# A change to a kernel

A Trainium2 kernel in raw Bass. Each change is traced through the code before it is run; then its result is given, and at the end why.

## The inputs

From the reference program:

~~~python
D_MODEL = 1024
BATCH = 1
SEQ = 512
DEPTH = 1
EPS = 1e-6
NEG_INF = -1e30
FORCE_SCORE = 1e4
N_BRANCH = 3
GMLP_WIDTH = 1024
GMLP_GROUPS = 4
GMLP_GROUP_DIM = GMLP_WIDTH // GMLP_GROUPS
GMLP_CHUNK = 128
NSA_HEADS = 16
NSA_KV_GROUPS = 4
NSA_HEAD_DIM = 64
NSA_HPG = NSA_HEADS // NSA_KV_GROUPS
NSA_Q_WIDTH = NSA_HEADS * NSA_HEAD_DIM
NSA_KV_WIDTH = NSA_KV_GROUPS * NSA_HEAD_DIM
CMP_BLOCK = 32
CMP_STRIDE = 16
CMP_HIDDEN = 256
SEL_BLOCK = 64
SEL_TOP_N = 16
WINDOW = 512
NSA_Q_CHUNK = 64
RNN_WIDTH = 1024
RNN_HEADS = 16
RNN_HEAD_DIM = RNN_WIDTH // RNN_HEADS
CONV_WIDTH = 4
LRU_C = 8.0
D_FF = -(-8 * D_MODEL // (3 * 256)) * 256
IN_SPLITS = (GMLP_WIDTH, GMLP_WIDTH, NSA_Q_WIDTH, 6 * NSA_KV_WIDTH, N_BRANCH * NSA_HEADS, RNN_WIDTH, RNN_WIDTH, N_BRANCH * D_MODEL)
D_IN = sum(IN_SPLITS)
DEPTH_2 = 2
HEAD_DIM = 64
N_HEADS_A = 8
N_HEADS_B = 8
N_KV_HEADS_B = 2
DILATED_BRANCHES = ((128, 1), (512, 4), (2048, 16))
WINDOW_B = 128
REL_BUCKETS = 32
RWKV_HEAD = 64
def setup_inputs(seed=0):
    out = dict(first_inputs(seed))
    for name, value in second_inputs(seed + 1).items():
        if name != "x":
            out[name + "_2"] = value
    return out
def setup_inputs(seed=0):
    import zlib
    import numpy as np
    out = dict(_drawn_inputs(seed))
    spreads = {}
    factors = {'gmlp_ln_b': 2.707,
     'nsa_pe_k': 8.0,
     'rnn_ba': 4.947,
     'rnn_bx': 3.595,
     'attn_sink_2': 8.0,
     'rk_gn_w_2': 2.744,
     'rk_gn_b_2': 6.57,
     'rk_w1_2': 6.127,
     'rk_w2_2': 5.954}
    for name, (base, spread) in spreads.items():
        noise = np.random.default_rng([zlib.crc32(name.encode()), seed]).standard_normal(out[name].shape)
        drawn = base * np.exp(spread * noise) if base else spread * noise
        out[name] = __import__('jax').numpy.asarray(drawn.astype(out[name].dtype))
    for name, factor in factors.items():
        out[name] = (out[name] * factor).astype(out[name].dtype)
    return out
~~~

## The kernel

This version passes the check below. Parts that the changes do not touch are left out, as marked.

~~~python
import math
import numpy as np
import concourse.bass as bass
from concourse import mybir
F32 = mybir.dt.float32
F32R = mybir.dt.float32r
BF16 = mybir.dt.bfloat16
ALU = mybir.AluOpType
ACT = mybir.ActivationFunctionType
AX = mybir.AxisListType
P = 128
S = 512
D = 1024
NB = D // P
QT = S // P
# ... lines 16 to 41 left out
GROUPS = (("w_v", "w_u", "w_q", "w_kv"), ("w_vt",), ("w_rg", "w_xr", "w_mb0", "w_mb1", "w_mb2", "w_o"),
          ("w_fi0", "w_fo0", "w_fi1", "w_fo1"), ("w_a2", "w_va"), ("w_ao",), ("w_m100", "w_m200", "w_m101", "w_m201"),
# ... lines 44 to 48 left out
STREAM += [("w_a2", 14 * 1024), ("w_va", 4096), ("w_ao", 8192)]
# ... lines 50 to 91 left out
    def at(self, *event):
        if self.counting:
            return self.values.get(event)
        return self.values[event]
# ... lines 96 to 98 left out
    def wait_ge(self, mark):
        if mark is None or self.signals.counting:
            return
        sem, value = mark
        if self.met.get(sem.name, 0) < value:
            self.met[sem.name] = value
            self.e.wait_ge(sem, value)
# ... lines 106 to 122 left out
def memory(nc, I, out):
    g = Core()
    g.I, g.out, g.sig = I, out, Signals(nc)
    g.at = g.sig.at
# ... lines 127 to 131 left out
    g.bank_of, g.bank_last, g.turn, g.rotating = {}, {}, 0, ROT
    def area(name, at, n, dtype=F32):
# ... lines 134 to 167 left out
    g.vec, at = {}, 0
# ... lines 169 to 180 left out
    L.hs = pair("h", W0, NB * S)
# ... lines 182 to 192 left out
    L.pre.nx, L.pre.out, L.pre.next_gain, L.pre.parts, L.pre.turned = "pre_mix", by_tokens(L.yB), L.yC[:, 0:2, :].rearrange(
        "p a b -> p (a b)"), L.hs, None
# ... lines 195 to 215 left out
    a = Shelf("compressed", W0 + 3 * NB * S + 4 * S, 4 * S)
    L.hid = a.take3(4, P)
    L.kc = a.take3(4, 2 * NCMP)
    L.w2 = a.take(4 * 64).rearrange("p (a b c) -> p a b c", a=2, b=2)
    a = Shelf("nsa_heads", SLOT0, 6 * UNIT)
    L.PT = [a.take(S) for _ in range(4)]
    late = [a.take(S) for _ in range(2)]
    L.PT += [a.take(S) for _ in range(2)] + [L.yC[:, j, :] for j in range(4, 8)] + late
    a.take(UNIT)
    L.PC = [a.take(S) for _ in range(2)]
    assert SPLIT0["w_rg"] % 3 == 0
    L.Pc = L.yC[:, 0:4, :].rearrange("p a b -> p (a b)")[:, 0:QT * 16 * NCMP].rearrange(
        "p (q h n) -> p q h n", q=QT, n=NCMP)
    a = Shelf("rglru", W1, END - W1)
    L.xc, L.ii = a.take3(NB, S), a.take3(NB, S)
    a.take(NB * S)
    L.rr, L.gl = three(x_area, S), L.yC
    gate_at = W1 + a.top
    L.bda, L.bdx = a.take3(NB, 64), a.take3(NB, 64)
    L.a2 = a.take(S)
    L.xs = [a.take(S + 3) for _ in range(2)]
    L.c8, L.hb = a.take(NB), a.take(2 * NB)
    L.sp_t = a.take3(6, NB)
    high = [area(f"y_hi{j}", at, NB * S, F32R) for j, at in enumerate((W1 + 2 * NB * S, W1))]
    low = [area(f"y_lo{j}", at, NB * S, F32R) for j, at in enumerate([W0 + c * NB * S for c in (2, 3, 4)] + [W1 + NB * S])]
    L.ys = [[high[c % 2], low[c]] for c in range(4)]
    L.mg = L.ii
    a = Shelf("merge", gate_at, 3 * S)
    L.gt, L.tt = [a.take(S) for _ in range(2)], a.take(S)
    F = Core()
    g.F = F
    F.hs = pair("ffn_h", W0, NB * S)
    F.prs = pair("ffn_p", W0 + 2 * NB * S, HFF * S)
    a = Shelf("ffn", W0 + 2 * NB * S + 2 * HFF * S, END - W0 - 2 * NB * S - 2 * HFF * S)
    F.sg, F.px = ([a.take(S) for _ in range(2)] for _ in range(2))
    ffn_out, ffn_gains = a.take3(QT, D), a.take(2 * D)
    A = Core()
    g.A = A
    A.hs = pair("attn_h", W0, NB * S)
    W2 = W0 + 2 * NB * S
    a = Shelf("attn", W2, 2 * NB * S + 6 * S + QT * S + QT * P + 16)
    A.qT, A.kT, A.kb = a.take3(NB, S), a.take3(4, S), a.take3(2, S)
    A.VA, A.VB = a.take3(QT, S), a.take3(QT, P)
    outs = W2 + a.top
    a.take(NB * S)
    A.sink, A.below = a.take(8), a.take(8)
# ... lines 262 to 267 stand in the diff
    A.nm = a.take(3 * 2 * 8 * QT).rearrange("p (n h c q) -> p n h c q", n=3, h=2, q=QT)
    a = Shelf("attn_in", W2B + 2 * QT * S, 3 * 1024 + 16 + S)
    A.oh, A.tab, A.bv, A.mask, A.vbT = a.take(1024), a.take(16), a.take(1024), a.take(1024), a.take(S)
    a = Shelf("attn_bias", W2B + 2 * QT * S + a.size, 6 * 896)
    A.BT = [a.take(896) for _ in range(6)]
    A.late_PT = [a.ap[:, j * S:(j + 1) * S] for j in range(8)]
    a = Shelf("attn_slots", SLOT0, 12 * S)
    A.PT += [a.take(S) for _ in range(12)]
    A.os = [area("attn_o_hi", outs, NB * S, F32R), area("attn_o_lo", W2, NB * S, F32R)]
    a = Shelf("attn_out", W2B, QT * D + 2 * D)
    attn_out, attn_gains = a.take3(QT, D), a.take(2 * D)
    g.M = []
    for layer in range(2):
        M = Core()
        g.M.append(M)
        at = W0 + layer * 2 * NB * S
        M.hs = pair(f"mlp{layer}_h", at, NB * S)
        M.hids = pair(f"mlp{layer}_p", at + 2 * NB * S, HMLP * S)
        a = Shelf(f"mlp{layer}", W0 if layer else W0 + 2 * NB * S + 2 * HMLP * S, 2 * NB * S)
        M.relu, M.square = ([a.take(S) for _ in range(2)] for _ in range(2))
        M.out, M.gains = a.take3(QT, D), a.take(2 * D)
    R = Core()
    g.R = R
    a = Shelf("rwkv", W0, 3 * NB * S + 4 * S)
    R.kv = a.take(2 * NB * S).rearrange("p (a b s) -> p a b s", a=2, s=S)
    R.rT = a.take3(NB, S)
    R.kT, R.vT = R.kv[:, 0], R.kv[:, 1]
    R.hT = R.vT
    R.lw, R.la = a.take(S), a.take(S)
    R.tg = a.take3(2, S)
    W3 = W0 + a.size
    R.mixes = [pair(f"mix{j}", W3 + 2 * j * NB * S, NB * S) for j in range(2)]
    a = Shelf("rwkv_in", W3 + 4 * NB * S, 48 + 3 * S)
    a.take(48)
    R.raw = [a.take(S) for _ in range(3)]
    R.small = pair("mix_small", W3 + 4 * NB * S + a.size, 3 * S)
    R.kept = three(x_area, S)
    a = Shelf("rwkv_own", W3 + 4 * NB * S + 48 + 3 * S + 2 * 3 * S, 48 + QT * P)
    R.own, R.scaled = a.take(48), a.take3(QT, P)
    R.diag = area("rwkv_diag", W0, 3 * len(ON_PE) * P).rearrange("p (k a f) -> p k a f", a=3, f=P)
    R.AR = [g.slots[(PIECE0["w_ro"] + (j + 1) % 3) % RING].rearrange("p (d c a t) -> p d c a t", d=2, a=2, t=CH) for j in range(3)]
    R.BR = [x_area[:, 2048 * j:2048 * (j + 1)].rearrange("p (a u t) -> p a u t", a=2, t=CH) for j in range(2)]
    a = Shelf("scan_a", SLOT0, 3 * UNIT)
    R.LK = a.take(2048).rearrange("p (a u t) -> p a u t", a=2, t=CH)
    R.X = a.take3(2 * NCH, CH)
# ... lines 313 to 355 left out
    L.t = outcome("merge", ("w_o",), NB, "pre_ffn", "w_fi0", by_tokens(L.yA), L.yB[:, 0:4, :].rearrange("p a b -> p (a b)"), F.hs,
                  stage="merge")
    F.t = outcome("ffn", ("w_fo0", "w_fo1"), HFF, "attn", "w_a2", ffn_out, ffn_gains, A.hs, F.sg, stage="ffn")
    A.t = outcome("attn_out", ("w_ao",), NB, "mlp0", "w_m100", attn_out, attn_gains, g.M[0].hs, stage="attn_out")
    M = g.M[0]
    M.t = outcome("mlp0_out", ("w_m200", "w_m201"), HMLP, "rwkv", "w_rr", M.out, M.gains, None, M.relu, R.hT)
    R.t = outcome("rwkv_out", ("w_ro",), NB, "mlp1", "w_m110", rwkv_out, rwkv_gains, g.M[1].hs, stage="rwkv_out")
# ... lines 363 to 365 left out
def cols(parts, k):
    return [p[:, k * S:(k + 1) * S] for p in parts]
def bank(g, pe, key, i=None):
    if i is None:
        i = g.turn % g.rotating
        g.turn += 1
# ... lines 372 to 376 left out
def filled(g, lane, key):
    lane.wait_ge(g.at("filled", key))
    return g.psum[g.bank_of[key]]
# ... lines 380 to 401 left out
def act_unit(g, act, s):
# ... lines 403 to 407 left out
    elif before_in_ring(s) >= 0:
# ... lines 409 to 418 left out
def gemm_steps(name, kt, blocks):
    last = GROUP_END[GROUP_OF[name]]
    for nb in blocks:
        late = []
        for n in range(nb * kt, (nb + 1) * kt):
            if n % 8 == 7 and SPLIT0[name] + n // 8 + 3 < last:
                if n < (nb + 1) * kt - 1:
                    yield "unit", SPLIT0[name] + n // 8 + 3
                else:
                    late = [("unit", SPLIT0[name] + n // 8 + 3)]
        yield "block", nb
        yield from late
def token_steps(name, sets):
    last = GROUP_END[GROUP_OF[name]]
    for n in range(sets):
        for k in range(1, NB, 2):
            s = SPLIT0[name] + (n * NB + k) // 2 + 3
            if k == NB - 1:
                for qt in range(QT):
                    yield "block", (n, qt)
            if s < last:
                yield "unit", s
def pe_gemm(g, pe, name, kt, blocks, part, ready, reads=False, after=None):
    for nb in blocks:
        key = (name, nb)
        ps = bank(g, pe, key)
        for k in range(kt):
            n = nb * kt + k
            s = SPLIT0[name] + n // 8
            hi, lo = (q[:, (n % 8) * P:(n % 8 + 1) * P] for q in halves(g, s))
            xh, xl = part(nb, k)
            pe.wait_ge(g.at("high", s))
            pe.wait_ge(g.at("low", s))
            for event in ready(nb, k):
                pe.wait_ge(g.at(*event))
            pe.e.matmul(ps[:, :], hi, xh, start=k == 0, stop=False, skip_group_check=True)
            pe.e.matmul(ps[:, :], hi, xl, start=False, stop=False, skip_group_check=True)
            m = pe.e.matmul(ps[:, :], lo, xh, start=False, stop=k == kt - 1, skip_group_check=True)
            if k == kt - 1:
                m.then_inc(*pe.up("pe_block", ("filled", key)))
            elif n % 8 == 7 or (reads and nb == blocks[-1]):
                m.then_inc(*pe.up("pe_part"))
            if n % 8 == 7:
                pe.mark("unit_read", s)
            if reads and nb == blocks[-1]:
# ... lines 464 to 470 stand in the diff
        else:
            banks = [g.psum[g.bank_of[(name, (0, qt))]] for qt in range(QT)]
        for k in range(0 if n else begun, NB):
            s = SPLIT0[name] + (n * NB + k) // 2
            hi, lo = (q[:, (k % 2) * 512:(k % 2) * 512 + 512] for q in halves(g, s))
            pe.wait_ge(g.at("high", s))
            pe.wait_ge(g.at("low", s))
            for qt, ps in enumerate(banks):
                for event in ready(k, qt):
                    pe.wait_ge(g.at(*event))
                xh, xl = (p[:, qt * P:(qt + 1) * P] for p in part(k))
                pe.e.matmul(ps[:, :], xh, hi, start=k == 0, stop=False, skip_group_check=True)
                pe.e.matmul(ps[:, :], xh, lo, start=False, stop=False, skip_group_check=True)
                m = pe.e.matmul(ps[:, :], xl, hi, start=False, stop=k == NB - 1, skip_group_check=True)
                if k == NB - 1:
                    m.then_inc(*pe.up("pe_block", ("filled", (name, (n, qt)))))
                elif k % 2 == 1 and qt == QT - 1:
# ... lines 488 to 493 stand in the diff
ON_PE = (4, 5, 6, 7)
def by_pe(c, k):
    return c == 0 and k in ON_PE
def out_steps(name, kt, last):
    for f in range(2 * kt):
        s = SPLIT0[name] + f // 2 + 3
        if f % 2 and s < GROUP_END[GROUP_OF[name]]:
            yield "unit", s
        if f == kt - 1 or (f == 2 * kt - 1 and not last):
            for q in range(QT):
                yield "block", (f // kt, q)
def seam_steps(name, kt):
    last = SPLIT0[name] + kt - 1
    apart = {kt - 6: last, kt - 4: last + 1, kt - 2: last + 2} if kt == NB else {kt - 3: last, kt + 1: last + 1, kt + 2: last + 2}
    for f in range(2 * kt - 8):
        s = SPLIT0[name] + f // 2 + 3
        if f % 2 and s < last:
            yield "unit", s
        if f in apart:
            yield "unit", apart[f]
        if f == kt - 1:
            for q in range(QT):
                yield "block", (0, q)
def half_of(n):
    return slice(n * 512, n * 512 + 512)
def pe_out_product(g, pe, ps, name, kt, n, k, q, part, ready, last):
    f = n * kt + k
    s = SPLIT0[name] + f // 2
    hi, lo = (w[:, half_of(f % 2)] for w in halves(g, s))
    xh, xl = (x[:, q * P:(q + 1) * P] for x in part(k))
    pe.wait_ge(g.at("high", s))
    pe.wait_ge(g.at("low", s))
    for event in ready(k):
        pe.wait_ge(g.at(*event))
    pe.e.matmul(ps[:, :], xh, hi, start=k == 0, stop=False, skip_group_check=True)
    pe.e.matmul(ps[:, :], xh, lo, start=False, stop=False, skip_group_check=True)
    m = pe.e.matmul(ps[:, :], xl, hi, start=False, stop=k == last, skip_group_check=True)
    if k == last:
        m.then_inc(*pe.up("pe_block", ("filled", (name, (n, q)))))
    elif f % 2 and q == QT - 1:
        m.then_inc(*pe.up("pe_part"))
    if f % 2 and q == QT - 1:
        pe.mark("unit_read", s)
def pe_seam_gemm(g, pe, name, kt, part, ready, t):
    banks = [bank(g, pe, (name, (0, q))) for q in range(QT)]
    for k in range(kt):
        for q in range(QT):
            pe_out_product(g, pe, banks[q], name, kt, 0, k, q, part, ready, kt - 1)
    banks = [bank(g, pe, (name, (1, q))) for q in range(QT)]
    for k in range(kt - 8):
        for q in range(QT):
            pe_out_product(g, pe, banks[q], name, kt, 1, k, q, part, ready, kt - 3)
    for q in range(QT):
        for k in (kt - 8, kt - 7, kt - 6, kt - 5, kt - 2, kt - 1, kt - 4, kt - 3):
            pe_out_product(g, pe, banks[q], name, kt, 1, k, q, part, ready, kt - 3)
# ... lines 549 to 551 left out
def pe_half_block(g, pe, t, nb, half):
    key, s, at = (t.next, nb), SPLIT0[t.next] + nb, 2 * P * half
# ... lines 554 to 556 left out
    for k in range(NB):
        hi, lo = (w[:, k * P:(k + 1) * P] for w in halves(g, s))
        xh, xl = (x[:, at:at + 2 * P] for x in cols(t.parts, k))
# ... lines 560 to 578 left out
def pe_out_gemm(g, pe, name, kt, part, ready, t=None):
    for n in range(2):
        banks = [bank(g, pe, (name, (n, q))) for q in range(QT)]
        late = LATE if t and n else 0
        for k, q in [(k, q) for k in range(kt - late) for q in range(QT)] + [(k, q) for q in range(QT) for k in range(kt - late, kt)]:
            if late and t.nx and q == QT - 1 and k in (kt - late + 2, kt - 1):
# ... lines 585 to 588 left out
            xh, xl = (x[:, q * P:(q + 1) * P] for x in part(k))
            pe.wait_ge(g.at("high", s))
            pe.wait_ge(g.at("low", s))
            for event in ready(k):
# ... lines 593 to 599 left out
            elif f % 2 and q == QT - 1:
# ... lines 601 to 642 left out
def turned_part(t, part, q, c):
    return part.rearrange("p (k t) -> p k t", t=S)[:, 4 * c:4 * c + 4, q * P:(q + 1) * P]
def act_turned(g, act, t, q, columns=(0, 1)):
    if t.turned is not None:
        for c in range(2):
            drain_copy(g, act, ("turned", t.nx, q, c), t.turned[:, 4 * c:4 * c + 4, q * P:(q + 1) * P], turned_block(g, act, t, q, c),
# ... lines 649 to 656 left out
def turned_events(nx, k):
    return [(part, (nx, q, k // 4)) for q in range(QT) for part in ("part_high", "part_low")]
# ... lines 659 to 676 left out
def act_out(g, act, t):
# ... lines 678 to 683 left out
    for q in range(QT):
        act_out_square(g, act, t, 1, q)
        act_out_root(g, act, t, q)
        if not t.nx:
            continue
# ... lines 689 to 733 left out
def dve_seam(g, dve, t, steps):
    for what, i in steps:
        if what == "unit":
            low_unit(g, dve, i)
        elif t.junk:
# ... lines 739 to 754 left out
def dve_out(g, dve, t):
    for what, i in out_steps(t.last, t.kt, True):
        if what == "unit":
            low_unit(g, dve, i)
        elif t.junk:
# ... lines 760 to 787 left out
def first_part_copies(g, lane, t):
    for what, i in out_steps(t.weights[0], t.kt, False):
        if what == "unit":
            act_unit(g, lane, i) if lane.name == "act" else low_unit(g, lane, i)
        elif turns(i[1]) == lane.name:
            key = (t.weights[0], i)
            drain_copy(g, lane, key, t.out[:, i[1], half_of(i[0])], filled(g, lane, key)[:, :], ("first_part", t.name, *i))
def high_part(g, act, key, src, part):
    act.e.activation(part[0], src, ACT.Copy).then_inc(*act.up("act_part_high", ("part_high", key)))
def low_part(g, lane, key, src, part):
    lane.wait_ge(g.at("part_high", key))
    lane.e.tensor_tensor(part[1], src, part[0].bitcast(F32), ALU.subtract).then_inc(
# ... lines 800 to 802 left out
def drain_copy(g, lane, key, dst, src, *events, last=True):
    events = events + ((("drained", key),) if last else ())
    if lane.name == "act":
        return lane.e.activation(dst, src, ACT.Copy).then_inc(*lane.up("act_drained", *events))
    return lane.e.tensor_copy(dst, src).then_inc(*lane.up("dve_drained", *events))
def turns(nb):
    return "act" if nb % 2 else "dve"
def part_of(parts):
    return lambda nb, k: cols(parts, k)
def pe_first_products(g, pe, q):
# ... lines 813 to 816 left out
    for part in ("part_high", "part_low"):
        pe.wait_ge(g.at(part, ("pre_mix", q, 0)))
    for k in range(2):
        hi, lo = (w[:, half_of(k)] for w in halves(g, s))
        xh, xl = (x[:, q * P:(q + 1) * P] for x in cols(L.hs, k))
# ... lines 822 to 825 left out
def pe_front(g, pe):
# ... lines 827 to 829 left out
    g.turn += 2 * QT
# ... lines 831 to 833 left out
    pe_token_gemm(g, pe, "w_v", 2, lambda k: cols(L.hs, k), lambda k, q: [(part, ("pre_mix", q, k // 4)) for part in ("part_high", "part_low")],
                  begun=2)
    pe.wait_ge(g.at("consts"))
    pe.wait_ge(g.at("bdm"))
    pe_gemm(g, pe, "w_u", NB, range(NB), part_of(L.hs), lambda nb, k: ())
# ... lines 839 to 847 left out
def act_front(g, act):
# ... lines 849 to 865 left out
    for what, i in token_steps("w_v", 2):
        if what == "unit":
            act_unit(g, act, i)
            continue
        half, qt = i
# ... lines 871 to 873 left out
    for what, i in gemm_steps("w_u", NB, range(NB)):
        if what == "unit":
            act_unit(g, act, i)
            continue
# ... lines 878 to 888 left out
def dve_front(g, dve):
# ... lines 890 to 909 left out
        for qt in range(QT):
# ... lines 911 to 917 left out
    for qt in range(QT):
        dve.e.tensor_scalar(L.V[:, qt, :], L.V[:, qt, :], st[:, qt, 0:1], None, ALU.subtract).then_inc(
            *dve.up("dve_ln", ("centred", qt)))
    for what, i in gemm_steps("w_u", NB, range(NB)):
        if what == "unit":
            low_unit(g, dve, i)
            continue
# ... lines 925 to 944 left out
    L, I = g.L1, g.I
# ... lines 946 to 959 left out
def pe_nsa_in(g, pe):
    L = g.L1
    pe_gemm(g, pe, "w_q", NB, range(NB), part_of(L.hs), lambda nb, k: ())
    pe_gemm(g, pe, "w_kv", NB, range(7), part_of(L.hs), lambda nb, k: ())
# ... lines 964 to 966 left out
    for k in range(NB):
        xh, xl = cols(L.hs, k)
# ... lines 969 to 973 left out
    pe_gemm(g, pe, "w_kv", NB, range(7, 8), part_of(L.hs), lambda nb, k: ())
    ps = bank(g, pe, "gates_t")
    pe.wait_ge(g.at("drained", "gates"))
    for qt in range(QT):
# ... lines 978 to 993 left out
def act_nsa_in(g, act):
    L = g.L1
    fence(g, act, "front")
    for what, i in gemm_steps("w_q", NB, range(NB)):
        if what == "unit":
            act_unit(g, act, i)
        elif turns(i) == "act":
# ... lines 1001 to 1006 left out
    for what, i in gemm_steps("w_kv", NB, range(8)):
        if what == "unit":
            act_unit(g, act, i)
        elif turns(i) == "act":
            for n, (dst, src) in enumerate(kv_parts(L, i, filled(g, act, ("w_kv", i)))):
                drain_copy(g, act, ("w_kv", i), dst, src, last=n == 3)
# ... lines 1013 to 1016 left out
def dve_nsa_in(g, dve):
    L = g.L1
    fence(g, dve, "front")
    for what, i in gemm_steps("w_q", NB, range(NB)):
        if what == "unit":
            low_unit(g, dve, i)
        elif turns(i) == "dve":
# ... lines 1024 to 1026 left out
    for what, i in gemm_steps("w_kv", NB, range(8)):
        if what == "unit":
            low_unit(g, dve, i)
        elif turns(i) == "dve":
            for n, (dst, src) in enumerate(kv_parts(L, i, filled(g, dve, ("w_kv", i)))):
                drain_copy(g, dve, ("w_kv", i), dst, src, last=n == 3)
            if i == 6:
                drain_copy(g, dve, "gates", L.gT[0:48, :], filled(g, dve, "gates")[0:48, :])
    end(g, dve, "nsa_in")
def pool_nsa_in(g, pool):
    L, I = g.L1, g.I
# ... lines 1038 to 1056 left out
def pe_compress(g, pe):
# ... lines 1058 to 1091 left out
    for qt in range(QT):
# ... lines 1093 to 1097 left out
    pe_token_gemm(g, pe, "w_vt", 1, lambda k: cols(L.hs, k), lambda k, q: ())
    for i in range(3):
        pe_nsa_scores(g, pe, 1, i)
def act_compress(g, act):
# ... lines 1102 to 1113 left out
    for qt in range(QT):
        act.wait_ge(g.at("cmp_shifted", qt))
        act.e.activation(L.Pc[:, qt], L.Pc[:, qt], ACT.Exp).then_inc(*act.up("act_cmp_exp", ("cmp_exp", qt)))
    for qt in (1, 3):
        key = ("w_vt", (0, qt))
        drain_copy(g, act, key, L.VV[:, qt, :], filled(g, act, key)[:, :])
# ... lines 1120 to 1122 left out
def dve_compress(g, dve):
# ... lines 1124 to 1127 left out
    drain_copy(g, dve, "kc", L.kc[0:64, :, 0:NCMP], keys, last=False)
    drain_copy(g, dve, "kc", L.kc[64:128, :, NCMP:2 * NCMP], keys, ("kc_ready",))
    for i in range(3):
        dve_nsa_maxima(g, dve, 0, i)
    drain_copy(g, dve, "vc", L.vcS[0:NCMP, :, :], filled(g, dve, "vc")[0:NCMP, 0:256].rearrange("p (a b) -> p a b", b=64), ("vc_ready",))
    dve.wait_ge(g.at("cneg_loaded"))
    for qt in range(QT):
# ... lines 1135 to 1139 left out
    for qt in range(QT):
# ... lines 1141 to 1150 left out
    for qt in range(QT):
        dve_compress_weights(g, dve, qt)
    for qt in (0, 2):
        key = ("w_vt", (0, qt))
        drain_copy(g, dve, key, L.VV[:, qt, :], filled(g, dve, key)[:, :])
# ... lines 1156 to 1176 left out
    at = 0
# ... lines 1178 to 1200 left out
    key = nsa_split(m)
# ... lines 1202 to 1204 left out
    key = nsa_split(m)
    if key:
        low_part(g, dve, key, *nsa_operand(g, key))
def pe_nsa_scores(g, pe, n, i):
# ... lines 1209 to 1215 left out
    for qt, at in score_blocks(i):
# ... lines 1217 to 1219 left out
    for qt, at in score_blocks(i):
        w = (qt + 1) * P
        if hh >= 2:
# ... lines 1223 to 1227 left out
            continue
# ... lines 1229 to 1236 left out
        for kt, at in weight_blocks(i):
# ... lines 1238 to 1247 left out
    for kt, at in weight_blocks(i):
# ... lines 1249 to 1258 left out
        for qt in range(QT):
# ... lines 1260 to 1271 left out
    for qt in range(QT):
# ... lines 1273 to 1297 left out
        for qt, at in score_blocks(i):
# ... lines 1299 to 1301 left out
def pt_copy(g, lane, n, i, par):
# ... lines 1303 to 1305 left out
    key = ("pt", n, i, par)
    drain_copy(g, lane, key, pt_slot(g, n, i, par)[:, 0:w], filled(g, lane, key)[:, 0:w], key)
def cpt_copy(g, lane, hh, par):
    if hh:
        lane.wait_ge(g.at("cpt_read", hh - 1))
    key = ("cpt", hh, par)
    drain_copy(g, lane, key, g.L1.PC[par][0:NCMP, :], filled(g, lane, key)[0:NCMP, :], key)
def act_nsa(g, act):
    L = g.L1
    for n, (hh, br) in enumerate(NSA_JOBS):
# ... lines 1316 to 1318 left out
        for i in range(3):
# ... lines 1320 to 1328 left out
            if br == 0 and hh and i == 1:
                drain_copy(g, act, ("o", hh - 1), L.yB[:, hh - 1, :], filled(g, act, ("o", hh - 1))[:, :])
        act_nsa_split(g, act, n + 4)
    act_unit(g, act, first_units("w_rg")[1])
    drain_copy(g, act, ("o", NB - 1), L.yB[:, NB - 1, :], filled(g, act, ("o", NB - 1))[:, :])
# ... lines 1334 to 1339 left out
        for qt, at in score_blocks(i):
# ... lines 1341 to 1354 left out
    for qt in range(2):
# ... lines 1356 to 1386 left out
        for qt in (3, 2):
# ... lines 1388 to 1402 left out
def pe_rglru(g, pe):
# ... lines 1404 to 1407 left out
    g.rotating, g.turn = ROT, HEADS_ROT
    pe_gemm(g, pe, "w_rg", NB, range(NB), part_of(L.hs), lambda nb, k: ())
    pe_gemm(g, pe, "w_xr", NB, range(NB), part_of(L.hs), lambda nb, k: (), after=after)
# ... lines 1411 to 1416 left out
        at = j * NB + nb
# ... lines 1418 to 1431 left out
def act_rglru(g, act):
# ... lines 1433 to 1437 left out
    for what, i in gemm_steps("w_rg", NB, range(NB)):
        if what == "unit":
            act_unit(g, act, i)
            continue
        act.e.activation(L.gl[:, i, :], filled(g, act, ("w_rg", i))[:, :], ACT.Gelu_apprx_tanh).then_inc(
            *act.up("act_rg", ("rg", i), ("drained", ("w_rg", i))))
        high_part(g, act, ("y", 0, i), L.yA[:, i, :], cols(L.ys[0], i))
    act.wait_ge(g.at("xs_zero"))
    for what, i in gemm_steps("w_xr", NB, range(NB)):
        if what == "unit":
            act_unit(g, act, i)
            continue
# ... lines 1450 to 1517 left out
def dve_rglru(g, dve):
# ... lines 1519 to 1523 left out
    for what, i in gemm_steps("w_rg", NB, range(NB)):
        if what == "unit":
            low_unit(g, dve, i)
            continue
        low_part(g, dve, ("y", 0, i), L.yA[:, i, :], cols(L.ys[0], i))
    for what, i in gemm_steps("w_xr", NB, range(NB)):
        if what == "unit":
            low_unit(g, dve, i)
            continue
# ... lines 1533 to 1549 left out
    L, I = g.L1, g.I
# ... lines 1551 to 1558 left out
def pe_merge(g, pe):
# ... lines 1560 to 1563 left out
    for c in range(3):
        name = f"w_mb{c}"
        pe_gemm(g, pe, name, NB, range(2 * NB), lambda nb, k: cols(L.ys[c] if nb % 2 else L.hs, k),
                lambda nb, k: split_events(("y", c, k)) if nb % 2 else (), reads=True, after=None if c else after)
    pe_seam_gemm(g, pe, "w_o", NB, lambda k: cols(L.ys[3], k), lambda k: split_events(("y", 3, k)), L.t)
# ... lines 1569 to 1574 left out
def act_branch(g, act, c, k):
# ... lines 1576 to 1583 left out
    high_part(g, act, ("y", c, k), branch(g, c)[:, k, :], cols(g.L1.ys[c], k))
# ... lines 1585 to 1587 left out
    key = (f"w_mb{c}", 2 * n)
    act.e.activation(g.L1.gt[n % 2], filled(g, act, key)[:, :], ACT.Sigmoid).then_inc(*act.up("act_gate", ("gate", c, n), ("drained", key)))
def act_merge(g, act):
    L = g.L1
    for c in range(3):
        for what, i in gemm_steps(f"w_mb{c}", NB, range(2 * NB)):
            if what == "unit":
                act_unit(g, act, i)
                continue
# ... lines 1597 to 1612 left out
    key = (f"w_mb{c}", 2 * n + 1)
# ... lines 1614 to 1623 left out
def dve_branch(g, dve, c, k):
    low_part(g, dve, ("y", c, k), branch(g, c)[:, k, :], cols(g.L1.ys[c], k))
def dve_merge(g, dve):
    L = g.L1
    scans = {2: (0, 1, 2), 3: (3,), 4: (4, 5), 6: (6, 7)}
    for c in range(3):
        for what, i in gemm_steps(f"w_mb{c}", NB, range(2 * NB)):
            if what == "unit":
                low_unit(g, dve, i)
                continue
            if c == 0 and i == 1:
# ... lines 1635 to 1637 left out
                continue
# ... lines 1639 to 1658 left out
def pe_ffn(g, pe):
    F = g.F
    pe_gemm(g, pe, "w_fi0", NB, range(3, 2 * HFF), part_of(F.hs), lambda nb, k: ())
    pe_out_gemm(g, pe, "w_fo0", HFF, lambda k: cols(F.prs, k), lambda k: split_events(("ffn", 0, k)))
    pe.mark("ffn_read", 0)
    pe_gemm(g, pe, "w_fi1", NB, range(2 * HFF), part_of(F.hs), lambda nb, k: ())
    pe_seam_gemm(g, pe, "w_fo1", HFF, lambda k: cols(F.prs, k), lambda k: split_events(("ffn", 1, k)), F.t)
def act_ffn(g, act):
    F = g.F
    fence(g, act, "merge")
    for j in range(2):
        name = f"w_fi{j}"
        for what, i in gemm_steps(name, NB, range(2 * HFF)):
# ... lines 1672 to 1674 left out
            elif i % 2 == 0:
# ... lines 1676 to 1679 left out
            else:
# ... lines 1681 to 1683 left out
                high_part(g, act, ("ffn", j, nb), F.px[nb % 2], cols(F.prs, nb))
# ... lines 1685 to 1688 left out
def dve_ffn(g, dve):
    F = g.F
    fence(g, dve, "merge")
    for j in range(2):
        name = f"w_fi{j}"
        for what, i in gemm_steps(name, NB, range(2 * HFF)):
            nb = i // 2
            if what == "unit":
                low_unit(g, dve, i)
            elif i % 2 == 1:
                ps = filled(g, dve, (name, i))
                dve.wait_ge(g.at("silu", j, nb))
                if nb >= 2 or j:
                    before = (j, nb - 2) if nb >= 2 else (j - 1, HFF - 2 + (nb + HFF) % 2)
                    for event in split_events(("ffn",) + before):
                        dve.wait_ge(g.at(*event))
                dve.e.tensor_tensor(F.px[nb % 2], ps[:, :], F.sg[nb % 2], ALU.mult).then_inc(
                    *dve.up("dve_drained", ("drained", (name, i)), ("product", j, nb), ("silu_read", j, nb)))
                low_part(g, dve, ("ffn", j, nb), F.px[nb % 2], cols(F.prs, nb))
        if j == 0:
            first_part_copies(g, dve, F.t)
    dve_seam(g, dve, F.t, seam_steps("w_fo1", HFF))
    end(g, dve, "ffn")
def pool_ffn(g, pool):
    F = g.F
    fence(g, pool, "merge")
    pool_gains(g, pool, F.t)
    pool_out(g, pool, F.t)
    end(g, pool, "ffn")
def pe_attn_in(g, pe):
    A = g.A
    def after(nb):
        if nb == 4:
            pe.wait_ge(g.at("table_loaded"))
            for half in range(2):
                ps = bank(g, pe, ("bv", half))
                pe.e.matmul(ps[0:16, :], A.tab[0:32, :], A.oh[0:32, half * 512:half * 512 + 512], start=True, stop=True,
                            skip_group_check=True).then_inc(*pe.up("pe_bias", ("filled", ("bv", half))))
    pe_gemm(g, pe, "w_a2", NB, range(3, 14), part_of(A.hs), lambda nb, k: (), after=after)
    g.turn = 1
    for nb in range(13):
        pe.wait_ge(g.at("drained", ("w_a2", nb)))
    for i in range(QT):
        pe_attn_scores(g, pe, 0, i)
    ps = bank(g, pe, "vb")
    pe.wait_ge(g.at("drained", ("w_a2", 13)))
# ... lines 1735 to 1743 stand in the diff
    A = g.A
    fence(g, act, "ffn")
    for what, i in gemm_steps("w_a2", NB, range(14)):
        if what == "unit":
            act_unit(g, act, i)
        elif turns(i) == "act":
            ps = filled(g, act, ("w_a2", i))
            if i < 8:
                act.e.activation(A.qT[:, i, :], ps[:, :], ACT.Copy, scale=0.125).then_inc(
                    *act.up("act_drained", ("drained", ("w_a2", i))))
            else:
                drain_copy(g, act, ("w_a2", i), A.kT[:, i - 8, :] if i < 12 else A.vbT, ps[:, :])
    for i in range(QT):
        act_attn_exps(g, act, 0, i)
# ... lines 1758 to 1767 stand in the diff
    fence(g, dve, "ffn")
    for what, i in gemm_steps("w_a2", NB, range(14)):
        if what == "unit":
            low_unit(g, dve, i)
        elif i == 5:
            dve_attn_rows(g, dve)
        elif turns(i) == "dve":
            ps = filled(g, dve, ("w_a2", i))
            if i < 8:
                dve.e.tensor_scalar(A.qT[:, i, :], ps[:, :], 0.125, None, ALU.mult).then_inc(
                    *dve.up("dve_drained", ("drained", ("w_a2", i))))
                continue
            if i < 12:
                drain_copy(g, dve, ("w_a2", i), A.kT[:, i - 8, :], ps[:, :])
                continue
            for gi in range(2):
                for c in range(2):
                    drain_copy(g, dve, ("w_a2", i), A.kb[64 * c:64 * c + 64, gi, :], ps[64 * gi:64 * gi + 64, :],
                               last=gi == 1 and c == 1)
    for i in range(QT):
        dve_attn_scores(g, dve, 0, i)
    drain_copy(g, dve, "vb", A.VB, filled(g, dve, "vb")[:, :].rearrange("p (a b) -> p a b", b=P))
    for what, i in token_steps("w_va", 1):
        if what == "unit":
            low_unit(g, dve, i)
# ... lines 1793 to 1803 stand in the diff
    dve.wait_ge(g.at("table_loaded"))
    dve.e.tensor_scalar(A.below, A.sink, -1.0, None, ALU.mult).then_inc(*dve.up("dve_sink"))
    for half in range(2):
        at = half_of(half)
        ps = filled(g, dve, ("bv", half))
        dve.e.tensor_tensor(A.bv[0:16, at], ps[0:16, :], A.mask[0:16, at], ALU.add).then_inc(
            *dve.up("dve_drained", ("drained", ("bv", half)), ("bv",)))
def pool_attn_in(g, pool):
    A, I = g.A, g.I
    fence(g, pool, "ffn")
    for dst, src in ((A.oh[0:32, :], I["onehot"][:, :]), (A.tab[0:32, :], I["rel_table"][:, :]), (A.mask[0:16, :], I["distance"][:, :]),
                     (A.sink, I["sink"][0, :].partition_broadcast(P))):
        pool.e.dma_start(dst, src).then_inc(*pool.up("table_landed", ("table_loaded",), by=16))
    pool.wait_ge(g.at("bv"))
    pool.e.dma_start(I["scratch"][:, :], A.bv[0:16, :]).then_inc(*pool.up("bv_landed", ("bv_stored",), by=16))
    pool.wait_ge(g.at("bv_stored"))
    pool.wait_ge(g.at("unit_read", SPLIT0["w_a2"] + 1))
    for n in range(3):
        pool_attn_bias(g, pool, n)
    end(g, pool, "attn_in")
def keys(n, qt):
    return (0, S) if n < 4 else (max(0, (qt - 1) * P), min(S, (qt + 2) * P))
def queries(n, kt):
    qs = [qt for qt in range(QT) if keys(n, qt)[0] <= kt * P < keys(n, qt)[1]]
    return qs, qs[0] * P, (qs[-1] + 1) * P
def attn_sets(n):
    return ((0,), (1,), (2,), (3,)) if n < 4 else ((0, 3), (1,), (2,))
def attn_blocks(n, i):
    return side_by_side(attn_sets(n)[i], lambda q: keys(n, q)[1] - keys(n, q)[0]) if i < len(attn_sets(n)) else ()
def attn_slot(g, n, i, par):
    late = (n - NB + 2) * 6 + 2 * i + par - 4
    return g.A.late_PT[late] if late >= 0 else g.A.PT[(8 * n + 2 * i + par) % ATT_SLOTS]
def pe_attn_scores(g, pe, n, i):
    A = g.A
    if not attn_blocks(n, i):
        return
    K = A.kT[:, n, :] if n < 4 else A.kb[:, (n - 4) // 2, :]
    banks = [bank(g, pe, ("ascore", n, i, par)) for par in range(2)]
    for qt, at in attn_blocks(n, i):
        a0, a1 = keys(n, qt)
        for par, ps in enumerate(banks):
            rows = slice(64 * par, 64 * par + 64)
            m = pe.e.matmul(ps[:, at:at + a1 - a0], A.qT[rows, n, qt * P:(qt + 1) * P], K[rows, a0:a1], start=at == 0, stop=True,
                            skip_group_check=True)
    m.then_inc(*pe.up("pe_score", ("filled", ("ascore", n, i, 0)), ("filled", ("ascore", n, i, 1))))
def pe_attn_transposes(g, pe, n, i):
    for par in range(2):
        ps = bank(g, pe, ("apt", n, i, par))
        for kt, at in attn_blocks(n, i):
            for j, qt in enumerate(queries(n, kt)[0]):
                m = pe.e.transpose(ps[:, at + j * P:at + (j + 1) * P], g.A.Pb[2 * (n % 3) + par][:, qt, kt * P:(kt + 1) * P], g.ident)
        m.then_inc(*pe.up("pe_pt", ("filled", ("apt", n, i, par))))
    if i == len(attn_sets(n)) - 1:
# ... lines 1857 to 1862 stand in the diff
        _, a0, a1 = queries(n, kt)
        for par in range(2):
            V = A.VA[:, kt, (2 * n + par) * 64:(2 * n + par) * 64 + 64] if n < 4 else A.VB[:, kt, (n - 4) // 2 * 64:(n - 4) // 2 * 64 + 64]
            m = pe.e.matmul(o[64 * par:64 * par + 64, a0:a1], V, attn_slot(g, n, i, par)[:, at:at + a1 - a0], start=kt == 0, stop=False,
# ... lines 1867 to 1874 stand in the diff
        pe.wait_ge(g.at("aweights_high", n))
        o, sets = bank(g, pe, ("ao", n), 6 + n % 2), len(attn_sets(n))
        for i in range(QT):
            if i < sets:
                pe_attn_transposes(g, pe, n, i)
            if n + 2 < NB:
                pe_attn_scores(g, pe, n + 2, i)
            if 0 < i <= sets:
                pe_attn_values(g, pe, n, i - 1, o)
        if sets == QT:
            pe_attn_values(g, pe, n, QT - 1, o)
        pe.mark("filled", ("ao", n))
    end(g, pe, "attn")
def act_attn_exps(g, act, n, i):
    A = g.A
    m = A.nm[:, n % 3]
    for qt, _ in attn_blocks(n, i):
        a0, a1 = keys(n, qt)
        for par in range(2):
            pb = A.Pb[2 * (n % 3) + par][:, qt, a0:a1]
            act.wait_ge(g.at("amaximum", n, i))
            act.e.activation(pb, pb, ACT.Exp, bias=m[:, par, 1, qt:qt + 1], accum_out=m[:, par, 2, qt:qt + 1]).then_inc(
                *act.up("act_exp", ("aexp", n)))
    if n >= 4 and i == 2:
        for par in range(2):
            h = 2 * (n - 4) + par
            act.e.activation(m[:, par, 3, :], m[:, par, 1, :], ACT.Exp, bias=A.sink[:, h:h + 1]).then_inc(*act.up("act_exp", ("aexp", n)))
def apt_copy(g, lane, n, i, par):
    if n >= 2:
        lane.wait_ge(g.at("apt_read", n - 2, min(i, len(attn_sets(n - 2)) - 1)))
    if n >= NB - 2:
        for m in range(NB - 3, NB):
            lane.wait_ge(g.at("bias_read", m))
    key = ("apt", n, i, par)
    w = sum(keys(n, kt)[1] - keys(n, kt)[0] for kt in attn_sets(n)[i])
    drain_copy(g, lane, key, attn_slot(g, n, i, par)[:, 0:w], filled(g, lane, key)[:, 0:w], key)
def attn_part(g, lane, n):
    return ("w_ao", n), filled(g, lane, ("ao", n))[:, :], cols(g.A.os, n)
def dve_attn_low(g, dve, n):
    low_part(g, dve, *attn_part(g, dve, n))
    dve.mark("drained", ("ao", n))
def act_attn(g, act):
    A = g.A
    for n in range(NB):
        for i in range(QT):
            for par in range(2 if i < len(attn_sets(n)) - 1 else 1 if i == len(attn_sets(n)) - 1 else 0):
                apt_copy(g, act, n, i, par)
            if i and n + 2 < NB:
                act_attn_exps(g, act, n + 2, i - 1)
            elif 0 < n < NB - 1:
                act_attn_exps(g, act, n + 1, QT - 1)
# ... lines 1926 to 1933 left out
def dve_attn_scores(g, dve, n, i):
    A = g.A
    for par in range(2):
        for qt, at in attn_blocks(n, i):
            a0, a1 = keys(n, qt)
            w, off = a1 - a0, 384 - qt * P + a0
            ps = filled(g, dve, ("ascore", n, i, par))
            dve.wait_ge(g.at("bias", n, par))
            if n >= 3:
                dve.wait_ge(g.at("aweights_read", n - 3))
            events = (("drained", ("ascore", n, i, par)), ("bias_read", n)) if qt == attn_sets(n)[i][-1] else ()
            dve.e.tensor_tensor_reduce(A.Pb[2 * (n % 3) + par][:, qt, a0:a1], ps[:, at:at + w],
                                       A.BT[2 * (n % 3) + par][:, 896 - off - w:896 - off][:, ::-1], 1.0, -3e38, ALU.add, ALU.max,
                                       A.nm[:, n % 3, par, 0, qt:qt + 1]).then_inc(*dve.up("dve_biased", *events))
    if attn_blocks(n, i):
        qs = attn_sets(n)[i]
        m = A.nm[:, n % 3, :, :, qs[0]::3][:, :, :, 0:len(qs)]
        dve.wait_ge(dve.newest)
        if n < 4:
            dve.e.tensor_scalar(m[:, :, 1], m[:, :, 0], -1.0, None, ALU.mult).then_inc(*dve.up("dve_maximum", ("amaximum", n, i)))
        else:
            below = A.below[:, 2 * (n - 4):2 * (n - 4) + 2].unsqueeze(2).broadcast_to((P, 2, len(qs)))
            dve.e.scalar_tensor_tensor(m[:, :, 1], m[:, :, 0], -1.0, below, ALU.mult, ALU.min).then_inc(
                *dve.up("dve_maximum", ("amaximum", n, i)))
def dve_attn_factors(g, dve, n):
    A = g.A
# ... lines 1960 to 1967 left out
    A = g.A
# ... lines 1969 to 1971 left out
def dve_attn(g, dve):
    for n in range(NB):
        sets = len(attn_sets(n))
        soon = {0: (0, 1), 1: (2,)} if n >= 3 else {0: (0,), 1: (1,), 2: (2,)}
        for i in range(QT):
# ... lines 1977 to 1980 left out
            if i == sets - 1:
                apt_copy(g, dve, n, i, 1)
            if n + 2 < NB:
                dve_attn_scores(g, dve, n + 2, i)
# ... lines 1985 to 2004 left out
    A = g.A
# ... lines 2006 to 2014 left out
def pe_attn_out(g, pe):
    A = g.A
    g.rotating = ROT
    pe_seam_gemm(g, pe, "w_ao", NB, lambda k: cols(A.os, k), lambda k: split_events(("w_ao", k)), A.t)
def act_attn_out(g, act):
    A = g.A
# ... lines 2021 to 2024 left out
    A = g.A
# ... lines 2026 to 2034 left out
def pe_mlp(g, pe, layer):
    M = g.M[layer]
    for j in range(2):
        pe_gemm(g, pe, f"w_m1{layer}{j}", NB, range(0 if j else 3, HMLP), part_of(M.hs), lambda nb, k: ())
        pe_out_gemm(g, pe, f"w_m2{layer}{j}", HMLP, lambda k: cols(M.hids, k), lambda k: split_events(("hid", layer, j, k)),
# ... lines 2040 to 2042 left out
def act_mlp(g, act, layer):
    M, nm = g.M[layer], f"mlp{layer}"
    fence(g, act, MLP_AFTER[layer])
    for j in range(2):
        name = f"w_m1{layer}{j}"
        for what, i in gemm_steps(name, NB, range(HMLP)):
            if what == "unit":
                act_unit(g, act, i)
                continue
# ... lines 2052 to 2058 left out
            high_part(g, act, ("hid", layer, j, i), M.square[i % 2], cols(M.hids, i))
# ... lines 2060 to 2074 left out
def dve_mlp(g, dve, layer):
# ... lines 2076 to 2079 left out
    for j in range(2):
        name = f"w_m1{layer}{j}"
        for what, i in gemm_steps(name, NB, range(HMLP)):
            if what == "unit":
                low_unit(g, dve, i)
                continue
# ... lines 2086 to 2091 left out
            low_part(g, dve, ("hid", layer, j, i), x, cols(M.hids, i))
# ... lines 2093 to 2119 left out
def mix_parts(g, c, k):
    return cols(g.R.mixes[WIDE[c][1]], k) if c in WIDE else cols(g.R.small, k % 3)
# ... lines 2122 to 2125 left out
def pe_side_gemm(g, pe, name, blocks, part, ready, after=None):
    banks = [bank(g, pe, (name, nb)) for nb in blocks]
    for k in range(NB):
        for nb, ps in zip(blocks, banks):
            hi, lo = (q[:, k * P:(k + 1) * P] for q in halves(g, SPLIT0[name] + nb))
            xh, xl = part(k)
            pe.wait_ge(g.at("high", SPLIT0[name] + nb))
            pe.wait_ge(g.at("low", SPLIT0[name] + nb))
            for event in ready(k):
# ... lines 2135 to 2140 left out
            elif nb == blocks[-1]:
# ... lines 2142 to 2145 left out
    key, h, d = ("mix_bank", k), g.R.hT[:, k, :], g.R.diag[:, ON_PE.index(k)]
# ... lines 2147 to 2158 left out
def pe_rwkv_in(g, pe, first):
    for k in ON_PE:
        pe_mix_half(g, pe, k, 1)
    for c, (name, _) in WIDE.items():
        part, ready = (lambda k: mix_parts(g, c, k)), (lambda k: split_events(("mix", c, k)))
        if c == 0:
            pe_side_gemm(g, pe, name, range(2), part, ready)
        pe_gemm(g, pe, name, NB, range(2 if c == 0 else 0, NB), lambda nb, k: part(k), lambda nb, k: ready(k),
# ... lines 2167 to 2171 left out
def act_mix_own(g, act, c, k):
    R, m = g.R, 8 * c + k
    for qt in range(QT):
# ... lines 2175 to 2177 left out
        before = (c, k - 3) if k >= 3 else ({2: 0, 3: 2}.get(c), (6, 7, 5)[k])
        if before[0] is not None:
            act.wait_ge(g.at("part_low", ("mix",) + before))
    elif c == 1:
# ... lines 2182 to 2190 left out
        before = (c, k - 3) if k >= 3 else ({4: 1, 5: 4}.get(c), (6, 7, 5)[k])
# ... lines 2192 to 2197 left out
    for qt in range(QT):
# ... lines 2199 to 2215 left out
def act_wide_block(g, act, c, nb):
# ... lines 2217 to 2219 left out
    drain_copy(g, act, (name, nb), {0: g.R.rT, 2: g.R.kT, 3: g.R.vT}[c][:, nb, :], filled(g, act, (name, nb))[:, :])
    if nb < NB - 1 and wide_unit(name, nb) is not None:
        act_unit(g, act, wide_unit(name, nb))
def act_rwkv_in(g, act, first):
# ... lines 2224 to 2231 left out
    for c, (name, _) in WIDE.items():
# ... lines 2233 to 2254 left out
        for what, i in gemm_steps(name, NB, range(n)):
            if what == "unit":
                act_unit(g, act, i)
                continue
# ... lines 2259 to 2303 left out
    R, I = g.R, g.I
# ... lines 2305 to 2348 left out
def pe_to_heads(g, pe, key, left, right, cross=0):
# ... lines 2350 to 2419 left out
        at = slice(8 * d + b, 8 * d + b + 1)
# ... lines 2421 to 2450 left out
def dve_head(g, dve, b):
# ... lines 2452 to 2489 left out
    elif b == 0:
# ... lines 2491 to 2503 left out
def pool_head(g, pool, b):
# ... lines 2505 to 2507 left out
    elif b == 0:
# ... lines 2509 to 2541 left out
def act_rows(g, act, b):
# ... lines 2543 to 2550 left out
    for d in range(2):
        for e in range(2):
            key = ("tbk", b, d, e)
            drain_copy(g, act, key, (R.TB, R.TK)[e][o][:, 8 * d:8 * d + 8, :], packed(filled(g, act, key)[:, :]), key)
            yield
    for h in range(2):
        key = ("tv", b, h)
        drain_copy(g, act, key, by_two(R.TV[o], h), packed(filled(g, act, key)[:, 0:256]), key)
# ... lines 2559 to 2624 left out
def act_middle(g, act, b):
    R, o = g.R, b % 2
    def whole(name, dst, d, level):
        key = (name, b, level, d)
        drain_copy(g, act, key, dst[:, 8 * d:8 * d + 8, :], packed(filled(g, act, key)[:, :]), key)
    def both(key, place):
        for j in range(2):
            k = key + (j,)
            drain_copy(g, act, k, place(j), packed(filled(g, act, k)[:, :]), k)
# ... lines 2634 to 2705 left out
def pe_advance(g, pe, b):
    R, o = g.R, b % 2
    AR, BR, XT, G1, TB, TK, TV = R.AR[b % 3], R.BR[o], R.XT[o], R.G1[o], R.TB[o], R.TK[o], R.TV[o]
    before, answer, change = ([g.psum[4 + k][:, j * CH:(j + 1) * CH] for k in range(2)] for j in range(3))
# ... lines 2710 to 2715 left out
    for i in range(NCH):
        at = [(d, (i, NCH - 1 - i)[d]) for d in range(2)]
# ... lines 2718 to 2727 left out
        elif b:
# ... lines 2729 to 2765 left out
    before, answer, change = (steps[:, :, j * CH:(j + 1) * CH] for j in range(3))
# ... lines 2767 to 2812 left out
def y_part(g, b):
    return ("w_ro", b), g.R.rT[:, b, :], cols(g.R.ys, b)
def act_tail(g, act, b):
# ... lines 2816 to 2823 left out
    for d in range(2):
# ... lines 2825 to 2829 left out
        elif b:
# ... lines 2831 to 2903 left out
def pe_ro(g, pe, n, k, q, first, last):
    R, f = g.R, n * NB + k
    key, s = ("w_ro", (n, q)), SPLIT0["w_ro"] + f // 2
    ps = bank(g, pe, key, 4 * n + q) if k == first else g.psum[4 * n + q]
    hi, lo = (w[:, half_of(f % 2)] for w in halves(g, s))
    xh, xl = (x[:, q * P:(q + 1) * P] for x in cols(R.ys, k))
# ... lines 2910 to 2967 left out
def pe_rwkv_out(g, pe):
# ... lines 2969 to 2985 left out
    g.turn = 0
# ... lines 2987 to 3007 left out
def act_gate_copy(g, act, b, d):
    key = ("o_gate", b, d)
    drain_copy(g, act, key, g.R.gates[b][:, d, :], filled(g, act, key)[:, :], ("gate_kept", b, d))
# ... lines 3011 to 3284 left out
def program(nc, I, out):
# ... lines 3286 to 3290 left out
    g.bank_last, g.turn, g.rotating = {}, 0, ROT
# ... lines 3292 to 3338 left out
def _layout(x):
# ... lines 3340 to 3366 left out
    o["w_va"] = _tm(w[:, 1024:1536])
# ... lines 3368 to 3399 left out
    I = {n: nc.dram_tensor(f"in_{n}", a.shape, mybir.dt.from_np(a.dtype), kind="ExternalInput").ap()
         for n, a in arrays.items()}
# ... lines 3402 to 3407 left out
~~~

## The check

Each version is built for the chip and then run in the instruction-level simulator with its race detector on. The run must end, and the outputs must be finite and agree with the reference within bounds. A version can fail by a data race, a semaphore race, a deadlock, NaN or inf, wrong values, a read of memory that it has not written, or a refusal by the build. The simulator fills memory that was never written with NaN and refuses most reads of bytes that still belong to an earlier tile. The race detector takes semaphore waits and drains, with what follows from them, as order. Queue order serves between TensorE's matmuls and transposes, except in the row-tile case below; on another engine it does not order a compute instruction's write after an earlier compute instruction's read, whatever the distance. It also counts as data races, when nothing orders them, two engines on one PSUM bank and 32-partition quadrant, reads included; two matmuls from different row tiles of one tiling mode into one bank and quadrant; and two Pool instructions in which different Q7 cores both read or both write the same 16 partitions, the cores being counted from each operand's start partition. A wait on an engine's compute instruction covers its earlier compute instructions. Most reads of SBUF or PSUM bytes last written under another tensor's name are refused, padding included.

## Change 1, to the kernel above

~~~diff
--- before.py
+++ after.py
@@ -262,6 +262,7 @@
     W2B = W2 + a.size
     a = Shelf("attn_late", W0, 2 * NB * S)
     late = [a.take3(QT, S) for _ in range(4)]
+    late = [late[0], late[2], late[1], late[3]]
     a = Shelf("attn_heads", W2B, 2 * QT * S + (ATT_SLOTS - 12) * S + 3 * 2 * 8 * QT)
     A.Pb = [a.take3(QT, S) for _ in range(2)] + late
     A.PT = [a.take(S) for _ in range(ATT_SLOTS - 12)]
@@ -464,7 +465,7 @@
                 pe.mark("read", name, k)
         if after:
             after(nb)
-def pe_token_gemm(g, pe, name, sets, part, ready, begun=0):
+def pe_token_gemm(g, pe, name, sets, part, ready, begun=0, between=None):
     for n in range(sets):
         if n or not begun:
             banks = [bank(g, pe, (name, (n, qt))) for qt in range(QT)]
@@ -488,6 +489,8 @@
                     m.then_inc(*pe.up("pe_part"))
             if k % 2 == 1:
                 pe.mark("unit_read", s)
+            if between:
+                between(k)
 GAINS = {"pre_mix": 0, "merge": 1, "pre_ffn": 2, "ffn": 3, "attn": 4, "attn_out": 5, "mlp0": 6, "mlp0_out": 7, "rwkv": 8, "rwkv_out": 9,
          "mlp1": 10, "mlp1_out": 11}
 LATE = 6
@@ -1735,9 +1738,12 @@
     for qt in range(QT):
         m = pe.e.transpose(ps[:, qt * P:(qt + 1) * P], A.vbT[:, qt * P:(qt + 1) * P], g.ident)
     m.then_inc(*pe.up("pe_bias", ("filled", "vb")))
-    pe_token_gemm(g, pe, "w_va", 1, lambda k: cols(A.hs, k), lambda k, q: ())
-    for i in range(QT):
-        pe_attn_scores(g, pe, 1, i)
+    def between(k):
+        if k in (3, 5):
+            g.turn = 6
+            for i in ((0, 1) if k == 3 else (2, 3)):
+                pe_attn_scores(g, pe, 1, i)
+    pe_token_gemm(g, pe, "w_va", 1, lambda k: cols(A.hs, k), lambda k, q: (), between=between)
     g.rotating, g.turn = HEADS_ROT, 0
     end(g, pe, "attn_in")
 def act_attn_in(g, act):
@@ -1758,10 +1764,11 @@
     for what, i in token_steps("w_va", 1):
         if what == "unit":
             act_unit(g, act, i)
-        elif turns(i[1]) == "act":
-            drain_copy(g, act, ("w_va", i), A.VA[:, i[1], :], filled(g, act, ("w_va", i))[:, :])
-    for i in range(QT):
-        act_attn_exps(g, act, 1, i)
+            continue
+        act_attn_exps(g, act, 1, i[1])
+    for qt in (1, 3):
+        key = ("w_va", (0, qt))
+        drain_copy(g, act, key, A.VA[:, qt, :], filled(g, act, key)[:, :])
     end(g, act, "attn_in")
 def dve_attn_in(g, dve):
     A = g.A
@@ -1793,11 +1800,11 @@
     dve_attn_factors(g, dve, 0)
     for qt in range(QT - 1):
         dve_attn_weighted(g, dve, 0, qt)
+    for i in range(QT):
+        dve_attn_scores(g, dve, 1, i)
     for qt in (0, 2):
         key = ("w_va", (0, qt))
         drain_copy(g, dve, key, A.VA[:, qt, :], filled(g, dve, key)[:, :])
-    for i in range(QT):
-        dve_attn_scores(g, dve, 1, i)
     end(g, dve, "attn_in")
 def dve_attn_rows(g, dve):
     A = g.A
@@ -1857,6 +1864,9 @@
         pe.mark("aweights_read", n)
 def pe_attn_values(g, pe, n, i, o):
     A = g.A
+    if n == i == 0:
+        for qt in range(QT):
+            pe.wait_ge(g.at("drained", ("w_va", (0, qt))))
     for par in range(2):
         pe.wait_ge(g.at("apt", n, i, par))
     for kt, at in attn_blocks(n, i):
@@ -1867,8 +1877,6 @@
                             skip_group_check=True)
     m.then_inc(*pe.up("pe_value", ("apt_read", n, i)))
 def pe_attn(g, pe):
-    for qt in range(QT):
-        pe.wait_ge(g.at("drained", ("w_va", (0, qt))))
     pe.wait_ge(g.at("drained", "vb"))
     for n in range(NB):
         pe.wait_ge(g.at("aweights_low", n))
~~~

### Trace

1. The diff, hunk by hunk.
- `late = [late[0], late[2], late[1], late[3]]`: permutes the four 4*S pieces behind `A.Pb[2..5]`, which lie over the `A.hs` pair.
- `pe_token_gemm`: gains `between=None`, called as `between(k)` at the end of each k trip.
- `pe_attn_in`: the scores of head 1 move into the `w_va` product, after k=3 (sets 0, 1) and k=5 (sets 2, 3), each with `g.turn = 6`.
- `act_attn_in`: the exps of head 1 run at the block steps; the `VA` copies for qt 1, 3 come after them.
- `dve_attn_in`: `dve_attn_scores(1, i)` now precedes the `VA` copies for qt 0, 2.
- `pe_attn_values` and `pe_attn`: the four waits on `("drained", ("w_va", (0, qt)))` move from the top of `pe_attn` to the first `pe_attn_values` call.

2. Addresses of the permuted pieces. `A.hs = pair("attn_h", W0, NB * S)` puts the high part at W0 and, by the shelf size of 2*NB*S, the low part at W0+8S. In units of S, `late[0]` is 0–3 (high, k 0–3), `late[1]` is 4–7 (high, k 4–7), `late[2]` is 8–11 (low, k 0–3) and `late[3]` is 12–15 (low, k 4–7). Head n uses `A.Pb[2 * (n % 3) + par]`. Head 1 therefore now has high k 0–3 and low k 0–3; head 2 has both parts of k 4–7. The shapes are unchanged.

3. Can DVE overwrite `hs` while `w_va` still reads it? Trip k reads `cols(A.hs, k)`, both parts, for four values of qt. `between(k)` stands at the indentation of the k loop, after the qt loop, so the scores at k=3 are issued after all reads of k 0–3. DVE writes `A.Pb[2]` and `A.Pb[3]` after `filled(g, dve, ("ascore", 1, 0, par))`, a `pe_score` increment on a later matmul. The Trainium skill's TensorE page states that matmuls start and end in program order, and the check counts a wait on an engine's compute instruction as covering its earlier compute instructions. Reads of k 0–3 are done, and trips 4–7 read only the other pieces. Sets 2 and 3 write qt 2 and 3 of the same two pieces. Closed by the permutation together with `if k in (3, 5)`.

4. Earlier writers and readers of `hs` bytes (the parts, and the subtract that reads `part[0]`): PE consumed all eight k in `w_a2` before this point, so the same `filled` wait orders them transitively. Head 2 writes k 4–7 only after `("ascore", 2, i, par)`, issued in `pe_attn` after the whole product. Is any `Pb` byte read under the old name? ACT exps read `[:, qt, a0:a1]`, with a0=0 and a1=512 for n=1, exactly what DVE wrote, after `("amaximum", n, i)`. That increment comes from an instruction that follows `dve.wait_ge(dve.newest)`. Nothing stale is read.

5. PSUM banks. The value of ROT is not printed; `4 * n + q` in `pe_ro` shows eight banks, and the former sequence gives a cross-check. With `g.turn = 1`, head 0 takes turns 1–8: banks 1–7, then 0. `vb` takes turn 9, bank 1. `w_va` takes turns 10–13, banks 2–5. The old head 1 began at turn 14, which is 6 modulo 8, the value the new code sets. At k=3: set 0 gets 6, 7; set 1 gets turns 8, 9, so 0, 1. At k=5: again 6, 7, 0, 1. The open sums in banks 2–5 are untouched, so no `start` clears their bits, since the PSUM page confines the clearing to the output's bank.

6. Reuse of those banks. The body of `bank` is left out after the choice of index; the reuse wait sits there, keyed by the bank's last owner as `bank_last` suggests. At k=3 the owners are `ascore` 0 (banks 6, 7, 0) and `vb` (bank 1), all drained by DVE before it reaches head 1. At k=5 the owners are `ascore` (1,0) and (1,1), whose `drained` events are made by `dve_attn_scores` for both par values. Each par has its own bank, so the two row tiles (rows 0–63 and 64–127) never share one undrained.

7. Does the wait at k=5 close a cycle? PE needs DVE to finish scores (1,0) and (1,1). DVE first runs scores 0, `vb`, the `w_va` steps, `dve_attn_factors(0)` and three `weighted` calls. `w_va` holds 4096 columns, four units. `token_steps` yields unit +3 at k=1; at k=3, 5 and 7 the s values +4, +5, +6 are not below `last`. Reuse of the ring needs unit +0, read at k=1, before the scores. So `low_unit` for +3 does not await a PE trip beyond k=1. On DVE the blocks do nothing. The factors need exps of head 0, which ACT performs before its own steps. Bias 1 comes from Pool, whose printed waits are the `ffn` fence, `bv`, `bv_stored` and an early `w_a2` unit; none concerns `w_va`. DVE proceeds and PE resumes.

8. ACT side: exps 0, unit +3, then four blocks. `i` is `(0, qt)`, so `i[1]` runs 0–3 and covers every set of head 1 once. Each waits for `amaximum` (1, i), available once PE has passed k=5. The copies for qt 1 and 3 then wait for `filled`. DVE scores of head 1 need nothing that ACT does after unit +3. PE trips 6 and 7 need unit +3 high and low, both issued earlier on their queues. No cycle appears.

9. Does moving `between` after the mark change `unit_read`? At k=3 and k=5 the `pe_part` increment stands on qt=3, and `pe.mark("unit_read", s)` still precedes the call. The later `pe_score` increment is not what the mark records. The three other printed or implied calls without `between` get None.

10. The moved waits. In `pe_attn`, with `HEADS_ROT` = 6 (banks 6 and 7 serve `ao`) and turn 0, transposes (0,0) take banks 0, 1; scores (2,0) take 2, 3; transposes (0,1) take 4, 5. Banks 2–5 hold `w_va` until DVE and ACT drain them, and these reuses rest on the wait inside `bank`, whose owner keys are the same `("w_va", (0, qt))`. `A.VA` is first read in `pe_attn_values(g, pe, 0, 0, o)`, where `n == i == 0` holds and all four qt are awaited before any matmul; later calls follow on the same queue. The wait for `vb` stays.

11. Do the delayed copies starve that wait? DVE copies after scores (1,3), ACT after exps (1,3); neither needs a `pe_attn` instruction. `apt_copy` writes its slots over ring bytes only after `filled` of a transpose issued after the whole product, so weights still being read are safe.

12. DVE neighbours: head 1 writes `nm[:, 1]` and `Pb[2..3]`, while the preceding factors and weights of head 0 use `Pb[0..1]` and `nm[:, 0]` by the same indexing; bodies of those two helpers are left out. Any overlap of `nm` with `vbT` is covered, since the `vb` transposes precede the head 1 scores on PE. ACT's `VA` copies touch qt 1, 3 and DVE's qt 0, 2: disjoint rows and banks.

13. Weighing: no fault was found. The riskiest new access is the DVE write of head 1's `Pb` over `hs` during `w_va`; it is closed by the swap of `late[1]` and `late[2]` and by the `filled` wait after k=3. The bank reset to 6 matches the four open banks 2–5, and the reuse at k=5 has a free-running drainer. What remains is the unprinted body of `bank`. The forecast is a pass.

Verdict before the run: it passes the check (chance of passing: 90 in 100).

### Result

The version passed the check.

## Why change 1 passed

A near version failed with a data race:

~~~text
RaceCondition: Single-core race (core 0)
WRITE(attn_late_92) without proper synchronization with prior op READ(attn_h_hi_89) which is PE instruction #5993, but this WRITE is only synchronized with PE instructions through #5978.
Prior Instruction I-7184 :  PE Matmult wait:S[dve_unit_low]>=188 out=[dt.float32@bank2_set:[[512, 128], [1, 512]]] in=[dt.float32r@weights_hi_52_set+1024:[[3072, 128], [1, 512]], dt.float32r@attn_h_hi_89_set+2048:[[4096, 128], [1, 128]]] start_tensor_calc=False stop_tensor_calc=False tile_size=(128, 128) tile_position=(0, 0) 
[cut]
~~~

From that version to this one:

~~~diff
--- before.py
+++ after.py
@@ -263,4 +263,5 @@
     a = Shelf("attn_late", W0, 2 * NB * S)
     late = [a.take3(QT, S) for _ in range(4)]
+    late = [late[0], late[2], late[1], late[3]]
     a = Shelf("attn_heads", W2B, 2 * QT * S + (ATT_SLOTS - 12) * S + 3 * 2 * 8 * QT)
     A.Pb = [a.take3(QT, S) for _ in range(2)] + late
@@ -1739,7 +1740,7 @@
     m.then_inc(*pe.up("pe_bias", ("filled", "vb")))
     def between(k):
-        if k in (2, 4):
+        if k in (3, 5):
             g.turn = 6
-            for i in (k - 2, k - 1):
+            for i in ((0, 1) if k == 3 else (2, 3)):
                 pe_attn_scores(g, pe, 1, i)
     pe_token_gemm(g, pe, "w_va", 1, lambda k: cols(A.hs, k), lambda k, q: (), between=between)
~~~

The easiest place to break is the DVE write of head 1's biased scores over `A.hs` while `w_va` still reads it. `A.Pb[2]` takes high k 0–3. With `late = [late[0], late[2], late[1], late[3]]`, `A.Pb[3]` takes low k 0–3. Scores issued after k=3 touch only pieces already read. DVE waits for `("filled", ("ascore", 1, i, par))`, and matmuls end in program order (the Trainium skill's TensorE page).

The near version lacked the swap, so `A.Pb[3]` was high k 4–7. After k=2, DVE could write its first tile, at k=4. The message names that read: `attn_h_hi_89_set+2048` is 4*S, for qt 0 in bank 2. Its order reaches only #5978. If that is set 0's last score matmul, two matmuls of set 1 and twelve of k=3 lead to #5993, the first matmul of k=4. The count fits.

The trips also differ, but trips 3 and 5 without the swap would leave the same write ahead of the k=4 read for set 0 (not run). The swap is the line that prevents it. The deciding rule, that queue order gives no cross-engine order without a semaphore wait, comes from the check and the message.

On a chip. No chip run of this version is shown, and a pass in the simulator leaves that open.

The trace in hindsight. The forecast was right. Steps 2 and 3 decided it: the four pieces, their new owners, and the reads finished before the `filled` wait.

Step 9 is false in "The three other printed or implied calls": the printed code has two other calls of `pe_token_gemm`, for `w_v` and `w_vt`.

Step 6 rested on the unprinted body of `bank`, step 10 on an unprinted value of `HEADS_ROT`, and step 12 on two unprinted helpers and a guessed overlap with `vbT`. The pass settles the doubt about `bank` for this check. The message's bank 2 for qt 0 agrees with step 5.

To carry over. When a product's input area is reused while the product still runs, map each reused piece to the k trips that read it, in both parts, and compare with the last trip before the wait that releases the writer.
